# A change to a kernel

A Trainium2 kernel in raw Bass. Each change is traced through the code before it is run; then its result is given, and at the end why.

## The inputs

From the reference program:

~~~python
D_MODEL = 1024
BATCH = 1
SEQ = 1024
DEPTH = 2
DEC_BATCH = 8
DEC_SEQ = 4
PAST_LEN = 8192
PAGE_SIZE = 128
N_EVEN = (DEPTH + 1) // 2
N_ODD = DEPTH // 2
GLA_HEADS = 4
GLA_V_WIDTH = D_MODEL // 2
GLA_DV = GLA_V_WIDTH // GLA_HEADS
GLA_DK = GLA_DV // 2
GLA_K_WIDTH = GLA_HEADS * GLA_DK
GLA_RANK = 16
GLA_TAU = 16.0
GLA_CHUNK = 16
S5_WIDTH = D_MODEL - GLA_V_WIDTH
S5_GROUP = 16
S5_GROUPS = S5_WIDTH // S5_GROUP
S5_STATE = 64
LRU_WIDTH = D_MODEL
LRU_BLOCKS = 8
LRU_BLOCK = LRU_WIDTH // LRU_BLOCKS
LRU_C = 8.0
CONV_WIDTH = 4
D_FF = 4 * D_MODEL
NORM_EPS = 1e-6
EVEN_IN_WIDTH = 2 * GLA_K_WIDTH + 2 * GLA_V_WIDTH + GLA_RANK + S5_WIDTH
kernel_name = 'hybrid_gla_s5_rglru_step'
~~~

The reference program's inputs, by name, type and shape:

~~~text
x_prompt: float32 [1, 1024, 1024]
x_sample: float32 [8, 4, 1024]
state_gla: float32 [1, 8, 4, 64, 128]
state_s5_re: float32 [1, 8, 32, 64]
state_s5_im: float32 [1, 8, 32, 64]
state_lru: float32 [1, 8, 1024]
state_conv: float32 [1, 8, 3, 1024]
norm_mix_even: float32 [1, 1024]
w_in_even: float32 [1, 1024, 2064]
gla_w_a2: float32 [1, 16, 256]
gla_b_a2: float32 [1, 256]
gla_norm: float32 [1, 512]
s5_a_re: float32 [1, 32, 64]
s5_a_im: float32 [1, 32, 64]
s5_log_dt: float32 [1, 32]
s5_b_re: float32 [1, 32, 64, 16]
s5_b_im: float32 [1, 32, 64, 16]
s5_c_re: float32 [1, 32, 16, 64]
s5_c_im: float32 [1, 32, 16, 64]
s5_d: float32 [1, 32, 16]
s5_w_glu: float32 [1, 512, 512]
s5_b_glu: float32 [1, 512]
w_out_even: float32 [1, 1024, 1024]
norm_mix_odd: float32 [1, 1024]
w_in_odd: float32 [1, 1024, 2048]
conv_w: float32 [1, 4, 1024]
conv_b: float32 [1, 1024]
lru_w_r: float32 [1, 8, 128, 128]
lru_b_r: float32 [1, 1024]
lru_w_i: float32 [1, 8, 128, 128]
lru_b_i: float32 [1, 1024]
lru_lam: float32 [1, 1024]
w_out_odd: float32 [1, 1024, 1024]
norm_mlp: float32 [2, 1024]
w_up: float32 [2, 1024, 4096]
w_down: float32 [2, 4096, 1024]
norm_final: float32 [1024]
~~~

## The kernel

This version passes the check below. Parts that the changes do not touch are left out, as marked.

~~~python
from contextlib import ExitStack
import concourse.bass as bass
from concourse import mybir
F32 = mybir.dt.float32
F32R = mybir.dt.float32r
ALU = mybir.AluOpType
ACT = mybir.ActivationFunctionType
P = 128
D = 1024
KT = D // P
SEQ = 1024
NB, NS = 8, 4
T = SEQ + NB * NS
# ... lines 14 to 33 left out
       "count": (360, 488)}
NCST = 488
class Chain:
    def __init__(self, eng, sem):
        self.eng, self.sem, self.n, self.var, self.per = eng, sem, 0, None, 0
    def run(self, ins):
        self.n += 1
        return ins.then_inc(self.sem, 1)
    def value(self):
        return self.n if self.var is None else self.var * self.per + self.n
    def wait(self):
        self.eng.wait_ge(self.sem, self.value())
    def link(self, ins):
        self.run(ins)
        self.wait()
    def loop(self, var, per):
        self.var, self.per, self.first = var, per, self.n
    def end(self, trips):
        assert self.n - self.first == self.per, (self.n - self.first, self.per)
        self.var, self.n = None, self.first + self.per * trips
def index(names):
    return {name: n for n, name in enumerate(names)}
HG = FT // 2
ODD_W = ["xb0", "xb1", "xb2"]
for _n in range(1, KT):
    ODD_W += [f"gate{_n - 1}"] + ([f"xb{_n + 2}"] if _n + 2 < KT else [])
ODD_W.append(f"gate{KT - 1}")
STREAM = index(["u0", "u1", "u2", "u3", "q0", "g0", "q1", "k0", "g1", "k1", "g2", "g3", "alr",
                "v0", "v1", "v2", "v3", "glu0", "glu1"] + [f"ez{j}" for j in range(KT // 2)]
               + [f"eo{j}" for j in range(KT // 2)]
               + ODD_W
               + [f"outo{m}" for m in range(KT)])
NT = len(STREAM)
RAW, SLOTS = 2, 4
POOL_LOADS = 27
ORDER = (6, 7, 4, 5, 2, 3, 0, 1)
UNITS = KT * 3
_odd = ["xb0", "xb1"]
for _n in range(KT):
    if _n < KT - 1:
        _odd += [f"r{_n}", f"gate{_n - 1}" if _n else "xb2", f"i{_n}"] + ([f"xb{_n + 2}"] if 0 < _n < KT - 2 else [])
_odd += [f"gate{KT - 2}", f"r{KT - 1}", f"i{KT - 1}", f"gate{KT - 1}"]
ACC = index(["u0", "u1", "u2", "norm0", "u3", "q0", "g0", "q1", "k0", "g1", "k1", "g2", "g3", "alr",
             "lg0", "v0", "lg1", "v2", "v1", "glu0", "glu1", "glu2", "glu3",
             "head0", "head1", "head2", "head3"] + [f"oute{m}" for m in range(KT)]
            + _odd + [f"outo{m}" for m in range(KT)])
S5R = index(["ab0t", "ab0r", "cd0a", "cd0b", "ab1t", "ab1r", "cd1a", "cd1b", "ef0a", "ef0b", "ab2t", "ab2r",
             "cd2a", "cd2b", "ef1a", "ef1b", "ab3t", "ab3r", "cd3a", "cd3b", "ef2a", "ef2b", "ef3a", "ef3b"])
XW, XB = 528, 264
UNIT = 512
RING_AT = (3584, 0, 3072)
F0, F1 = 1, 0
A11, S1, S2, S4, S3, A12, A22 = range(7)
D_S1, D_S4, D_A11, D_S2, D_S3, D_A22, D_A12 = range(7)
D_BLOCK = ((1, 1), (0, 1), (0, 0), (0, 1), (1, 1), (1, 0), (0, 0))
# ... lines 89 to 95 stand in the diff
LAST_MARK = UP_MARKS + TURN_MARKS * TURNS + UP_MARKS + DOWN_MARKS
LAST_EV = UP_EVS + TURN_EVS * TURNS + UP_EVS + KT
LAST_UNIT = UP_UNITS + TURN_UNITS * TURNS + UP_UNITS + DOWN_UNITS
W_SUMS, H_SUMS = 8, 6
H_COUNT = PAIR_UNITS * TURNS + 4
TURN_SQS, TURN_RELUS = 6, 4
SQ_COUNT, RELU_COUNT = TURN_SQS * TURNS + 4, TURN_RELUS * TURNS + 2
X_PARTS = 28
X_ORDER = (ORDER, tuple(range(KT)))
X_ROWS = ((4, 5, 6, 7, 2, 3, 0, 1), tuple(range(KT)))
PARTS_REST = [(name, i) for i in range(4) for name in ("t2", "b22")] + [(name, i) for name in ("t3", "b21", "n4") for i in range(4)]
PARTS = ([(name, i) for i in range(4) for name in ("b11", "t1")] + PARTS_REST,
         [("b11", 0), ("t1", 0), ("b11", 1), ("t1", 1), ("b11", 2), ("b11", 3), ("t1", 2), ("t1", 3)] + PARTS_REST)
X_COUNT = tuple({part: n + 1 for n, part in enumerate(parts)} for parts in PARTS)
X_SLOT = {part: n for n, part in enumerate(
    [("t1", 2), ("t1", 3)] + [(name, i) for i in range(4) for name in ("t2", "b22")]
    + [("b21", i) for i in range(4)] + [("n4", 0), ("n4", 1)])}
SPLIT = {}
_at = 0
for _name, _n in (("norm0", KT), ("z", 4), ("zg", 4), ("o", 4), ("norm2", KT), ("mix", 8)):
    SPLIT[_name] = _at
    _at += _n
SSQ_N = KT - 1
NSUM = ((0, 0, 512), (1, 512, 1024), (0, 1024, T))
L = 8
NC = SEQ // L
PQ = 4
GQ = 8
NG = 4
CW = NC + 2 * NB
YW = NC + NB
GC = 128
NGC = SEQ // GC
BL = 16
NBL = GC // BL
LR = 96
MAGIC = 1.5 * 2.0 ** 23
CUT12 = 1.5 * 2.0 ** 13
TWO_PI_1, TWO_PI_2 = 6.28125, 0.0019353071795864769
def trunk_kernel(nc, x_t, w_stream, w_mlp, par_d, par5_d, cst_d, w_a2, w_ri, st_gla, odd_lru, odd_conv,
                 y_t, s5_out, lru_out, conv_out, gla_p, gla_s):
    u_scr = nc.dram_tensor("u_scratch", (NG, P, L, CW), F32, kind="Internal").ap()
    y_scr = nc.dram_tensor("y_scratch", (NG, P, GQ, YW), F32, kind="Internal").ap()
    t_scr = nc.dram_tensor("t_scratch", (NG, (2 * L - 1) * 16, P), F32, kind="Internal").ap()
    z_scr = nc.dram_tensor("z_scratch", (NG, P, T), F32, kind="Internal").ap()
    g_scr = nc.dram_tensor("g_scratch", (NG, P, T), F32, kind="Internal").ap()
    xz_scr = nc.dram_tensor("xz_scratch", (KT, P, T), F32, kind="Internal").ap()
    with ExitStack() as ctx:
        def sem(name):
            return ctx.enter_context(nc.semaphore(name))
        def sb(stack, name, shape, dt=F32):
            return stack.enter_context(nc.sbuf_tensor(name, shape, dt))
        with ExitStack() as spare:
            QM1 = sb(spare, "QM1", [P, 2 * T])
            QI1 = sb(spare, "QI1", [P, 2 * SEQ])
# ... lines 151 to 163 left out
        with ExitStack() as spare:
            TH = sb(spare, "TH", [P, 2, T], F32R)
            TR = sb(spare, "TR", [P, 4, XW], F32R)
# ... lines 167 to 217 left out
                S = sb(gla, "S", [P, 2, P])
# ... lines 219 to 221 left out
        X = sb(ctx, "X", [P, KT, T])
# ... lines 223 to 231 left out
        with ExitStack() as area:
            XZ = sb(area, "XZ", [P, 4, XW], F32R)
        XP = sb(ctx, "XP", [P, 3 + SEQ + 7 * NB])
        WRI = sb(ctx, "WRI", [P, 2, 2, P])
        acc = ctx.enter_context(nc.psum_tensor("acc", [P, 2, NCH, 512], F32))
        ms = ctx.enter_context(nc.psum_tensor("ms", [P, 2, 512], F32))
# ... lines 238 to 247 left out
        glb = acc[:, :, :, :].rearrange("p s c n -> p (s c) n")
        SKV = ((5, 1), (0, 3))
        GLB = (3, 4, 5, 0, 1, 2)
        def z_bank(u):
            b = ms[:, 1, :] if u % 2 else glb[:, GLB[4], :] if u < 20 else ms[:, 0, :]
# ... lines 253 to 282 left out
        mark = [sem("mark0"), sem("mark1")]
        evict = [sem("evict0"), sem("evict1")]
# ... lines 285 to 314 left out
            return par[:, PAR[name][0] + n:PAR[name][0] + n + 1]
        def p5c(name):
            return p5[:, PAR5[name][0]:PAR5[name][1]]
        def c_(name):
            return cst[:, CST[name][0]:CST[name][1]]
        def cut(ap):
            return ap.rearrange("p (c n) -> p c n", n=CH)
        def bank(t):
            return acc[:, t % 2, :, 0:CH]
        def cols_of(c):
            return slice(c * CH, (c + 1) * CH)
        def done_wait(eng, name):
            t = ACC[name]
            eng.wait_ge(acc_done[t % 2], t // 2 + 1)
        def read_wait(eng, name):
            t = ACC[name]
            eng.wait_ge(acc_read[t % 2], t // 2 + 1)
        def s5_done_wait(eng, name):
            eng.wait_ge(s5_done, S5R[name] + 1)
        def s5_read_wait(eng, name):
            eng.wait_ge(s5_read, S5R[name] + 1)
        def split_wait(eng, n, per=0):
            eng.wait_ge(w_ready, per + (n + 1))
        def sq_base(r):
            return KT + 4 + KT * (r - 1)
        def sq_row(r, i):
            return 3 if i == 0 else 1 if i == KT - 1 and r % 2 else (i - 1) % 3
        def sq_used(r, i):
            return 5 if i == KT - 1 and r % 2 else 0
        def pieces(x):
            return x.rearrange("p a b -> p (a b)")
        def xs(layer, name, i, part):
            if name == "b11":
                return pieces((HH, HL)[part][:, 2:4, :])[:, i * XW:(i + 1) * XW]
            if name == "t1" and i < 2:
                return XZ[:, 2 * i + part, :]
            if name == "n4" and i > 1:
                return TR[:, 2 * (i - 2) + part, :]
            if name == "t3":
                return pieces((WH, WL)[part][:, :, :])[:, UNIT + i * XW:UNIT + (i + 1) * XW]
            n = X_SLOT[name, i]
            return (XH, XL)[part][:, X_ROWS[layer][n // 2], n % 2 * XW:(n % 2 + 1) * XW]
        def x_temp(name, i):
            n = 2 * i + ("c3", "c2").index(name)
            return pieces(HB[:, 4 * (n // 4):4 * (n // 4) + 2, :])[:, n % 4 * XW:(n % 4 + 1) * XW]
        def ring(w, at):
            at = RING_AT[at] if at < 3 else (at - 2) * UNIT
            return pieces(w[:, :, :])[:, at:at + UNIT]
        def halves(x):
            return x.rearrange("p (a b) -> p a b", a=2)
        RAWS = (WR, WD)
        W_A11, W_A12 = ([w[:, F0, c * UNIT:(c + 1) * UNIT] for w in RAWS] for c in range(2))
        W_A21, W_A22 = ([w[:, F1, c * UNIT:(c + 1) * UNIT] for w in RAWS] for c in range(2))
        W_SUM = (cst[:, :], sum1[:, :])
        D_A11_AT, D_A21_AT = ([w[:, F0, c * UNIT:(c + 1) * UNIT] for w in RAWS] for c in range(2))
# ... lines 370 to 376 stand in the diff
                tuple(pieces(HB[:, u:u + 2, :])[:, 3 * XW:4 * XW] for u in (0, 4))))
        HID_ROW = (TT[:, 0, :], HV0[:, :])
        SN = tuple((h[0][0], h[1][1], h[0][1]) for h in HID)
        SN_OF = tuple((B_X[g], B_Y[g], B_X[g]) for g in range(2))
        REST_H = ((HH[:, 0, :], HL[:, 0, :]), (TH[:, 0, :], TH[:, 1, :]))
        END_H = tuple((HH[:, 2 + u, :], HL[:, 2 + u, :]) for u in range(2))
        def pair_h(part, d):
            return pieces((HH, HL)[part][:, 0:2, :])[:, d % 3 * XW:(d % 3 + 1) * XW]
        def pair_at(d):
            return PAIR_AT[d % 3]
        def pair_mark(d):
            return d // 2 * 5 + (5 if d % 2 else 1)
        def down_bank(m):
            return acc[:, (m + 1) % 2, :, 0:CH]
        def up_source(g, j):
            return (W_A11, W_SUM, W_A11, W_SUM, W_A21, W_A12, W_A22)[j][g]
        def pair_source(d):
            return (W_SUM, W_SUM, D_A11_AT, W_SUM, D_A21_AT, D_A22_AT, D_A12_AT)[d // 2][d % 2]
        def pair_h_source(d):
            p, k = d // 2, d % 2
            return (HID[0][k][1], HID[1][k][1], HID[0][k][0], HID[0][k][1], HID[0][k][0], HID[0][k][1], HID[1][k][0])[p]
        def down_source(g, j):
            return RAWS[g][:, :, 2 * P * j:2 * P * (j + 1)]
        ident, tri = c_("ident"), c_("tri").rearrange("p (i n) -> p i n", i=NBL)
        def VV(q):
            return (VH0, VH1)[(q + 1) % 2][:, 0:2 * PQ * YW].rearrange("p (r q n) -> p r q n", r=2, q=PQ)
        def HV(q):
            return (VH0, VH1)[(q + 1) % 2][:, :].rearrange("p (r q n) -> p r q n", r=2, q=PQ)
        def YR(q):
            return (VH0, VH1)[(q + 1) % 2][:, 0:L * YW].rearrange("p (l n) -> p l n", l=L)
        def GV(q):
            flat = G if q == 0 else UR[:, :, :].rearrange("p l n -> p (l n)")
            return flat[:, 0:2 * PQ * NC].rearrange("p (r q n) -> p r q n", r=2, q=PQ)
        RS0 = TT[:, 1, :]
        RAW_U = (TT[:, 0, :], G[:, 0:T], Q[:, 0, :], Q[:, 1, :])
        YG = G[:, :].rearrange("p (g n) -> p g n", g=GQ)
        ALR = UR[:, :, :].rearrange("p l n -> p (l n)")[0:LR, 0:T]
        block = ctx.enter_context(nc.Block())
        @block.sync
        def _(sp):
            sp.dma_start(par[:, :], par_d).then_inc(par_in, 16)
            for k in range(KT):
                if k == 6:
                    sp.dma_start(p5[:, :], par5_d).then_inc(par5_in, 16)
                sp.dma_start(X0[:, k, :], x_t[k]).then_inc(x_in[k], 16)
            sp.dma_start(cst[:, 0:NCST], cst_d).then_inc(cst_in, 16)
            for half in range(LR // 16):
                sp.dma_start(wa2[16 * half:16 * half + 16, :], w_a2).then_inc(wa2_in, 16)
            def store_u(q):
                sp.wait_ge(ur_done, q + 1)
                sp.dma_start(u_scr[q], UR[:, :, :]).then_inc(u_out, 16)
            def load_u(q):
                sp.wait_ge(u_out, 16 * (q + 1))
                if q >= 2:
                    s5_done_wait(sp, f"ef{q - 2}b")
# ... lines 432 to 514 left out
            for i, k in enumerate(ORDER):
# ... lines 516 to 520 left out
                sp.dma_start(X[:, k, :], xz_scr[k]).then_inc(x_in[k], 16)
# ... lines 522 to 561 left out
            for c in range(NCH):
                for k in range(0, KT, 2):
                    sp.wait_ge(y_ready, c * KT + k + 2)
                    sp.dma_start(y_t.rearrange("k p t -> p k t")[:, k:k + 2, cols_of(c)], X[:, k:k + 2, cols_of(c)])\
# ... lines 566 to 569 left out
        def _(pool):
# ... lines 571 to 577 left out
            def mlp(layer):
                def h_sum(out, a, b, op):
                    return pool.tensor_tensor(out, a, b, op).then_inc(pair_h_sum, 1)
                def turn(i):
                    m, u, h = i * TURN_MARKS + 2 * UP_MARKS, i * TURN_UNITS + 2 * UP_UNITS, i * H_SUMS + H_SUMS * TURNS * layer
                    sq, ready = i * TURN_SQS + SQ_COUNT * layer, i * PAIR_UNITS + H_COUNT * layer
                    def adding(p, q):
                        pool.wait_ge(mark[layer], m + (5 * p + q + 2))
# ... lines 586 to 617 left out
        def _(pe):
# ... lines 619 to 820 left out
            def gla_front(it):
# ... lines 822 to 831 left out
                for i in range(NBL):
                    at, keys = (c * NBL + i) * 2 * BL, (i + 1) * BL
                    last = pe.matmul(glb[0:keys, GLB[b], i * 2 * BL:(i + 1) * 2 * BL], KX[:, b, i * GC:i * GC + keys],
                                     QM[p][:, at:at + 2 * BL], start=True, stop=True)
                last.then_inc(sc_done, 1)
            def gla_back(it):
# ... lines 838 to 841 left out
                if c:
                    pe.wait_ge(s_ready, it)
                    pe.matmul(glb[:, GLB[2 + b], 0:2 * GC], S[:, p, :], QI[p][:, c * 2 * GC:(c + 1) * 2 * GC],
                              start=True, stop=False)
                for e in range(2):
                    h = 2 * p + e
                    last = pe.matmul(glb[:, GLB[2 + b], e * GC:(e + 1) * GC], V[:, c, h * P:(h + 1) * P],
# ... lines 849 to 853 left out
                for e in range(2):
                    h = 2 * p + e
                    last = pe.matmul(glb[64 * e:64 * e + 64, GLB[5], 0:P], KTR[:, b, 64 * e:64 * e + 64],
# ... lines 857 to 872 left out
            def sample_scores():
# ... lines 874 to 877 left out
                for p in range(2):
                    last = pe.matmul(glb[0:32, GLB[0], p * 64:(p + 1) * 64], KN[p][:, SEQ:T], QM[p][:, 2 * SEQ:2 * T],
                                     start=True, stop=True)
                last.then_inc(sm_done, 1)
            def sample_outputs(p):
# ... lines 883 to 886 left out
                for e in range(2):
                    h, at = 2 * p + e, p * 64 + e * 32
                    pe.matmul(glb[:, GLB[2], at:at + 32], vs[:, h * P:(h + 1) * P], SC[0:32, 0, at:at + 32],
                              start=(h == 0), stop=False, skip_group_check=True)
                two = glb[:, GLB[2], p * 64:(p + 1) * 64].rearrange("p (e n) -> p e n", e=2)
# ... lines 892 to 896 left out
            def sample_states(p):
                pe.wait_ge(smk_ready, p + 1)
                pe.wait_ge(s_ready, 2 * NGC)
                for s in range(NB):
                    for e in range(2):
                        h = 2 * p + e
                        last = pe.matmul(glb[64 * e:64 * e + 64, GLB[SKV[p][s // 4]], (s % 4) * P:(s % 4 + 1) * P],
# ... lines 904 to 929 left out
            for h in range(4):
                t = ACC[f"head{h}"]
                pe.wait_ge(sq_done, KT + h + 1)
                claim(t)
                for c in range(NCH):
                    last = mm(acc[:, t % 2, c, 0:CH], ones[:, :], TT[:, h % 2, cols_of(c)], True, True)
                last.then_inc(acc_done[t % 2], 1)
                if h == 1:
                    for u in range(20, 23):
                        z_unit(u)
            z_unit(23)
            def first_outputs():
                n, t = STREAM["eo0"], ACC["oute0"]
                split_wait(pe, n)
                for pair in ((0, 1), (2, 3)):
                    for j in range(2):
                        if pair[0] == 0:
                            claim(t + j)
                        for k in pair:
                            if j == 0:
                                pe.wait_ge(xl_done, SPLIT["o"] + k + 1)
                            for c in range(NCH):
                                for i, (w, x) in enumerate(PASSES):
                                    last = mm(acc[:, (t + j) % 2, c, 0:CH],
                                              w[:, n % SLOTS, j * 512 + k * P:j * 512 + (k + 1) * P],
                                              XOPS[x](k)[:, cols_of(c)], k == 0 and i == 0, k == 3 and i == 2)
                        if pair[1] == 3:
                            last.then_inc(acc_done[(t + j) % 2], 1)
            first_outputs()
            for j in range(2, KT):
                n, t, last = STREAM["eo0"] + j // 2, ACC[f"oute{j}"], j == KT - 1
                split_wait(pe, n)
                claim(t)
                product(t, lambda k: n % SLOTS, lambda k: (j % 2) * 512 + k * P, XOPS, ks=(2, 3, 0, 1) if last else range(4),
                        free=last)
            def norm_row(r):
                pe.wait_ge(ssq_add, SSQ_N * r)
                for b, lo, hi in NORMS:
                    pe.matmul(b[:, 0:hi - lo], ones[:, :], TT[:, 3, lo:hi], start=True, stop=True).then_inc(sum_done, 1)
            def mlp(layer, r):
                def segment(out, at, name, start, stop, first, norms=None):
                    for h in range(2):
                        for i in range(4):
                            if first and h == 0:
                                pe.wait_ge(xs_ready, X_PARTS * layer + X_COUNT[layer][name, i])
                            hi, lo = (halves(xs(layer, name, i, part)) for part in range(2))
                            for j, (w, x) in enumerate(((WH, hi), (WH, lo), (WL, hi))):
                                last = pe.matmul(out[:, h, :], ring(w, at)[:, i * P:(i + 1) * P], x[:, h, :],
                                                 start=start and i == 0 and j == 0, stop=stop and i == 3 and j == 2,
                                                 skip_group_check=True)
                    last.then_inc(mark[layer], 1)
                def up(g, units, evs, snaps, first=False):
                    def at(j):
                        pe.wait_ge(u_ready[layer], units + (j + 1))
                        return UP_AT[g][j]
                    def snapped(n):
                        pe.wait_ge(snap, 3 * HG * layer + snaps + n)
                    if not first:
                        pe.wait_ge(evict[layer], evs - (2 if g else 3))
                    segment(B_X[g], at(A11), "b11", True, False, first)
                    if first:
                        read_wait(pe, "oute6" if layer == 0 else "outo6")
                        read_wait(pe, "oute7" if layer == 0 else "outo7")
                    elif not g:
                        pe.wait_ge(evict[layer], evs)
                    segment(B_Y[g], at(S1), "t1", True, False, first)
                    snapped(1)
                    segment(B_X[g], at(S2), "t2", False, False, first)
                    if first:
                        norm_row(r)
                    snapped(2)
                    segment(B_Y[g], at(S4), "b22", False, True, first)
                    snapped(3)
                    segment(B_X[g], at(S3), "t3", False, False, first)
                    if first:
                        pe.wait_ge(sum_read, 3 * (r - 1) + 1)
                    if g:
                        pe.wait_ge(evict[layer], evs - 1)
                    segment(B_Z[g], at(A12), "b21", True, True, first)
                    pe.wait_ge(evict[layer], evs + 2)
                    segment(B_X[g], at(A22), "n4", False, True, first)
                def pair(units, evs, hiddens):
                    for d in range(PAIR_UNITS):
                        p, k = d // 2, d % 2
                        pe.wait_ge(u_ready[layer], units + (d + 1))
                        pe.wait_ge(h_ready, hiddens + (H_COUNT * layer + d + 1))
                        high, low = (halves(pair_h(part, d)) for part in range(2))
                        at = pair_at(d)
# ... lines 1018 to 1024 stand in the diff
                                for j, (w, x) in enumerate(((WH, high), (WH, low), (WL, high))):
                                    last = pe.matmul(B_PAIR[q][:, h, :], ring(w, at)[:, q * P:(q + 1) * P], x[:, h, :],
                                                     start=p in (D_S1, D_A11, D_A12) and k == 0 and j == 0,
                                                     stop=p in (D_S4, D_A22, D_A12) and k == 1 and j == 2,
                                                     skip_group_check=True)
                            if k == 1 or q == 3:
                                last.then_inc(mark[layer], 1)
                def down_weight(w, spots, m, k):
                    at = (1 - k) * 2 * P + m % 2 * P
                    return ring(w, spots[m // 2])[:, at:at + P]
                def down(spots, units, evs, hiddens, rows):
                    pe.wait_ge(h_ready, H_COUNT * layer + hiddens)
                    for m in range(KT):
                        if m % 2 == 0:
                            pe.wait_ge(u_ready[layer], units + (m // 2 + 1))
                        pe.wait_ge(evict[layer], evs(m))
                        for k in range(2):
                            high, low = rows[k]
                            for c in range(NCH):
                                for i, (w, h) in enumerate(((WH, high), (WH, low), (WL, high))):
                                    last = mm(down_bank(m)[:, c, :], down_weight(w, spots, m, k), h[:, cols_of(c)],
                                              k == 0 and i == 0, k == 1 and i == 2)
                        last.then_inc(mark[layer], 1)
                def first_sum():
                    pe.wait_ge(fin_add, SSQ_N)
                    mm(ms[:, 0, 0:CH], ones[:, :], TT[:, 3, cols_of(0)], True, True).then_inc(sum_done, 1)
                def add_square(q):
                    c, m = q // KT, q % KT
                    pe.wait_ge(fin_sq, q + 1)
                    if q == 2 * KT:
                        pe.wait_ge(sum_read, 10)
                    mm(ms[:, c % 2, 0:CH], ones[:, :], TT[:, m % 4, cols_of(c)], m == 0, m == KT - 1)\
                        .then_inc(sum_done if m == KT - 1 else fin_used, 1)
                def last_down(spots):
                    pe.wait_ge(h_ready, H_COUNT * layer + H_COUNT)
                    for c in range(NCH):
                        for m in range(KT):
                            q = c * KT + m
                            b = q % 6
                            if q in (0, 2, 4, 6):
                                pe.wait_ge(u_ready[layer], LAST_UNIT + q // 2 + 1)
                            if q in (0, 3):
                                pe.wait_ge(evict[layer], LAST_EV - (q == 0))
                            if q >= 6:
                                pe.wait_ge(fin_read, q - 5)
                            for k in range(2):
                                for i, (w, h) in enumerate(((WH, HH), (WH, HL), (WL, HH))):
                                    last = mm(acc[:, 1 - b // 3, b % 3, 0:CH], down_weight(w, spots, m, k), h[:, 2 + k, cols_of(c)],
                                              k == 0 and i == 0, k == 1 and i == 2)
                            last.then_inc(fin_done, 1)
                            if q == KT + 3:
                                first_sum()
                            if q >= KT + 4:
                                add_square(q - 4)
                    for q in range(NCH * KT - 4, NCH * KT):
# ... lines 1080 to 1085 left out
                with pe.Fori(0, TURNS) as i:
                    units, evs, snaps = i * TURN_UNITS + UP_UNITS, i * TURN_EVS + UP_EVS, i * 6 + 3
                    up(1, units, evs, snaps)
                    pair(units + UP_UNITS, evs + ODD_EVS, i * PAIR_UNITS)
                    up(0, units + (UP_UNITS + PAIR_UNITS), evs + (ODD_EVS + PAIR_EVS), snaps + 3)
                units, evs = TURNS * TURN_UNITS + UP_UNITS, TURNS * TURN_EVS + UP_EVS
                up(1, units, evs, TURNS * 6 + 3)
                down(REST_AT, units + UP_UNITS, lambda m: evs + (3 if m == 0 else 4 if m == 1 else UP_EVS + m - 1),
# ... lines 1094 to 1109 left out
            pe.wait_ge(evict[0], LAST_EV + KT - 1)
            project("xb0", "xb0", xn=SPLIT["norm2"])
            pe.wait_ge(evict[0], LAST_EV + KT)
# ... lines 1113 to 1134 left out
        def _(act):
# ... lines 1136 to 1168 left out
            def square(r, i, k):
                if i >= 4:
                    act.wait_ge(ssq_add, SSQ_N * (r - 1) + max(i - 3, sq_used(r, i)))
                act.activation(TT[:, sq_row(r, i), :], X[:, k, :], ACT.Square).then_inc(sq_done, 1)
# ... lines 1173 to 1177 left out
            def up_hi(layer, g, j, free, raws, sums):
                if free is not None:
                    act.wait_ge(mark[layer], free)
# ... lines 1181 to 1187 left out
            def pair_hi(layer, d, free, raws, sums, again):
                p, k = d // 2, d % 2
                act.wait_ge(mark[layer], free)
# ... lines 1191 to 1200 left out
            def pair_h_hi(layer, d, free, sq, sums, t1s):
                p, k = d // 2, d % 2
                if d >= 3:
                    act.wait_ge(mark[layer], free)
# ... lines 1205 to 1215 left out
            def down_hi(layer, g, j, at, free, raws):
                act.wait_ge(mark[layer], free)
# ... lines 1218 to 1220 left out
            def x_split(r):
# ... lines 1222 to 1231 left out
                def plain(name, i, k, c):
                    if name != "b11":
                        free_row(X_SLOT[name, i])
                    act.activation(xs(layer, name, i, 0), X[:, k, c * XW:(c + 1) * XW], ACT.Identity, scale=p_col(G_NORM[r], k))\
# ... lines 1236 to 1248 left out
                def scaled(i):
                    act.activation(x_temp("c2", i), X[:, order[i], XW:2 * XW], ACT.Identity, scale=p_col(G_NORM[r], order[i]))\
# ... lines 1251 to 1267 left out
            def snapshot(layer, g, n, after):
                act.wait_ge(mark[layer], after)
# ... lines 1270 to 1327 left out
            def residual(r):
                def x_hi(i, k):
                    act.activation(XH[:, k, :], X[:, k, :], ACT.Identity, scale=p_col(G_NORM[r], k)).then_inc(xh_done, 1)
                act.preload_act_table_set(ROOTS)
                for m in range(KT):
                    act.wait_ge(evict[0], LAST_EV + m + 1)
# ... lines 1334 to 1339 left out
                    if m == 4:
                        act.wait_ge(mark[0], LAST_MARK + 4)
                        hi(POOL_LOADS + 1)
                act.wait_ge(mark[0], LAST_MARK + KT)
# ... lines 1344 to 1351 left out
            def last_norm():
# ... lines 1353 to 1360 left out
                for c in range(NCH):
                    for m in range(KT):
# ... lines 1363 to 1369 left out
                        act.activation(TT[:, row, cols_of(c)], X[:, m, cols_of(c)], ACT.Square).then_inc(fin_sq, 1)
# ... lines 1371 to 1582 left out
            for it in range(2 * NGC):
# ... lines 1584 to 1587 left out
                act.activation(Q[:, p, c * GC:(c + 1) * GC], glb[:, GLB[2 + b], 0:GC], ACT.Copy)
                act.activation(K[:, p, c * GC:(c + 1) * GC], glb[:, GLB[2 + b], GC:2 * GC], ACT.Copy).then_inc(o_read, 1)
# ... lines 1590 to 1600 left out
            four = glb[:, GLB[2], 0:128].rearrange("p (a e n) -> p a e n", a=2, e=2)
# ... lines 1602 to 1628 left out
            def mlp(layer):
                def squared(g, u, relus, evs):
# ... lines 1631 to 1633 left out
                    else:
                        act.wait_ge(evict[layer], evs)
# ... lines 1636 to 1640 left out
                def block_squared(u, c, relus, evs=None):
                    if evs is None:
                        act.wait_ge(t_ready, RELU_COUNT * layer + relus)
                    else:
                        act.wait_ge(evict[layer], evs)
# ... lines 1646 to 1651 left out
                def end_hi(u):
                    act.wait_ge(h_sq, SQ_COUNT * layer + SQ_COUNT - 1 + u)
                    if u:
                        act.activation(END_H[1][0][:, 0:XW], HID[1][1][0], ACT.Copy)
                        act.activation(END_H[1][0][:, XW:2 * XW], HID[1][1][1], ACT.Copy).then_inc(h_hi, 1)
# ... lines 1657 to 1665 left out
                def turn(i):
                    m, sums, raws = i * TURN_MARKS + UP_MARKS, i * 8 + 4, i * 32
                    units, sq, w, h = m + UP_MARKS, i * TURN_SQS, i * W_SUMS, i * H_SUMS
# ... lines 1669 to 1712 left out
                    e, up_raws = units + PAIR_MARKS, raws + 48
# ... lines 1714 to 1727 left out
                m, sums, raws = TURNS * TURN_MARKS + UP_MARKS, TURNS * 8 + 4, TURNS * 32
# ... lines 1729 to 1829 left out
        def _(dve):
            step = Chain(dve, dve_step)
            link = step.link
            def tt(out, a, b, op):
                return dve.tensor_tensor(out, a, b, op)
# ... lines 1835 to 2207 left out
            for m in range(4):
# ... lines 2209 to 2212 left out
                if m == 2:
                    dve.memset(glb[:, GLB[0]:GLB[1] + 1, 0:2 * GC], 0.0).then_inc(sc_zero, 1)
# ... lines 2215 to 2218 left out
            def mask_scores(it):
# ... lines 2220 to 2223 left out
                tt(SC[:, b, :].rearrange("p (e i n) -> p i e n", e=2, n=BL),
                   glb[:, GLB[b], 0:2 * GC].rearrange("p (i e n) -> p i e n", e=2, n=BL),
# ... lines 2226 to 2236 left out
            for it in range(2 * NGC):
# ... lines 2238 to 2246 left out
                if c == 0:
                    dve.tensor_copy(S[:, p, :], glb[:, GLB[5], 0:P]).then_inc(s_ready, 1)
                else:
                    dve.wait_ge(s_ready, it)
                    stt(S[:, p, :], S[:, p, :], gs[p][:, 4, c:c + 1], glb[:, GLB[5], 0:P], ALU.mult, ALU.add)\
# ... lines 2252 to 2267 left out
            tt(SC[0:32, 0, 0:128].rearrange("p (e n) -> p e n", e=4), glb[0:32, GLB[0], 0:128].rearrange("p (e n) -> p e n", e=4),
# ... lines 2269 to 2280 left out
            for p in range(2):
                dve.wait_ge(skv_done, p + 1)
                for b in range(2):
                    half = SS[p][:, 4 * b:4 * b + 4, :]
                    tt(half, half, glb[:, GLB[SKV[p][b]], :].rearrange("p (s n) -> p s n", s=4), ALU.add).then_inc(sst_ready, 1)
# ... lines 2286 to 2317 left out
            def add_to_residual(m, t, per5=0, before=None):
# ... lines 2319 to 2321 left out
                tt(cut(X[:, m, :]), cut(X[:, m, :]), bank(t), ALU.add).then_inc(acc_read[t % 2], 1)
# ... lines 2323 to 2347 left out
            def x_rests(r):
# ... lines 2349 to 2358 left out
                def x(i, c):
                    return X[:, order[i], c * XW:(c + 1) * XW]
# ... lines 2361 to 2442 left out
            def residual(r):
                def x_lo(i):
                    dve.wait_ge(xh_done, SPLIT[f"norm{r}"] + i + 1)
                    stt(XL[:, i, :], X[:, i, :], p_col(G_NORM[r], i), XH[:, i, :].bitcast(F32), ALU.mult, ALU.subtract)\
                        .then_inc(xl_done, 1)
                dve.wait_ge(evict[0], LAST_EV)
                for m in range(KT):
                    dve.wait_ge(mark[0], LAST_MARK + m + 1)
                    tt(cut(X[:, m, :]), cut(X[:, m, :]), down_bank(m), ALU.add).then_inc(evict[0], 1)
# ... lines 2452 to 2458 left out
                        lo_w(POOL_LOADS + 1)
                x_lo(KT - 1)
                sum_square(r, KT - 2)
                sum_square(r, KT - 1)
                lo_w(POOL_LOADS + 2)
                lo_w(POOL_LOADS + 3)
            def mlp(layer):
                r = 2 * layer + 1
                def relu(out, x, columns):
                    return stt(out, x, 0.0, columns, ALU.max, ALU.mult)
                def c12(g, m, n):
                    dve.wait_ge(snap, 3 * HG * layer + n + 3)
                    dve.wait_ge(mark[layer], m + 4)
                    tt(halves(HID[g][0][1]), halves(HID[g][0][1]), B_Y[g], ALU.add).then_inc(evict[layer], 1)
                def c22(g, m):
                    dve.wait_ge(mark[layer], m + 5)
                    tt(halves(HID[g][1][1]), halves(HID[g][1][1]), B_X[g], ALU.add).then_inc(evict[layer], 1)
                def c11(g, m):
                    dve.wait_ge(mark[layer], m + 6)
                    tt(halves(HID[g][0][0]), halves(HID[g][0][0]), B_Z[g], ALU.add).then_inc(evict[layer], 1)
                def first_relu(g, e):
                    dve.wait_ge(evict[layer], e + 3)
                    relu(HID_ROW[g], HID_ROW[g], RS[:, :]).then_inc(t_ready, 1)
                def block_relu(u, c, e=None):
                    if e is not None:
                        dve.wait_ge(evict[layer], e)
                    relu(HID[1][u][c], HID[1][u][c], RS[:, c * XW:(c + 1) * XW]).then_inc(t_ready, 1)
                def c21_relu(m):
                    dve.wait_ge(mark[layer], m + 7)
                    relu(halves(HID[1][1][0]), B_X[1], halves(RS[:, 0:XW])).then_inc(evict[layer], 1)
                def second_relu(g, m):
                    dve.wait_ge(mark[layer], m + 7)
                    relu(halves(HID[g][1][0]), B_X[g], halves(RS[:, 0:XW])).then_inc(evict[layer], 1)
                    relu(HID[g][1][1], HID[g][1][1], RS[:, XW:2 * XW]).then_inc(evict[layer], 1)
                def rest_lo(u):
                    dve.wait_ge(h_hi, H_COUNT * layer + H_COUNT - 3 + u)
                    tt(REST_H[u][1], TT[:, u, :], REST_H[u][0].bitcast(F32), ALU.subtract).then_inc(h_ready, 1)
                def end_lo(u):
                    dve.wait_ge(h_hi, H_COUNT * layer + H_COUNT - 1 + u)
                    high, low = END_H[u]
                    if u:
                        tt(low[:, 0:XW], HID[1][1][0], high[:, 0:XW].bitcast(F32), ALU.subtract)
                        tt(low[:, XW:2 * XW], HID[1][1][1], high[:, XW:2 * XW].bitcast(F32), ALU.subtract).then_inc(h_ready, 1)
                    else:
                        tt(low, HV0[:, :], high.bitcast(F32), ALU.subtract).then_inc(h_ready, 1)
                def turn(i):
                    m, e, n, u = i * TURN_MARKS + UP_MARKS, i * TURN_EVS + UP_EVS, i * 6 + 3, i * TURN_UNITS + UP_UNITS
                    sums, raws, hs = i * 8 + 4, i * 32, i * PAIR_UNITS + H_COUNT * layer
                    def w_lo(d):
                        unit_lo(layer, pair_at(d), u + (UP_UNITS + d + 1), pair_source(d))
                    def x_lo(d):
                        dve.wait_ge(h_hi, hs + (d + 1))
                        tt(pair_h(1, d), pair_h_source(d), pair_h(0, d).bitcast(F32), ALU.subtract).then_inc(h_ready, 1)
                    def add(p, q):
                        dve.wait_ge(mark[layer], m + (UP_MARKS + 5 * p + q + 2))
# ... lines 2514 to 2519 stand in the diff
                    def s1_sum(k):
                        for f in (F0, F1):
                            dve.wait_ge(raw_in[k][f], 16 * HG * layer + raws + 32)
                        w_sum(W_SUM[k], D_A21_AT[k], D_A22_AT[k], ALU.add)
                    def s3_sum(k):
                        w_sum(D_A21_AT[k], D_A11_AT[k], D_A21_AT[k], ALU.subtract)
                    def s2_s4_sums(k):
                        dve.wait_ge(u_ready[layer], u + (UP_UNITS + k + 1))
                        w_sum(W_SUM[k], W_SUM[k], D_A11_AT[k], ALU.subtract)
                        dve.wait_ge(pair_w_sum, ws + (6 if k else 3))
                        w_sum(W_SUM[k], D_A12_AT[k], W_SUM[k], ALU.subtract)
                    second_relu(0, m - UP_MARKS)
                    up_lo(layer, 1, S1, u + 2)
                    up_lo(layer, 1, S2, u + 3)
                    up_sum(layer, 1, S4, sums, None, u + 2)
                    up_lo(layer, 1, S4, u + 4)
                    for k in range(2):
                        dve.wait_ge(h_sq, SQ_COUNT * layer + i * TURN_SQS + (k + 1))
                        tt(HID[0][k][1], HID[0][k][1], HID[0][k][0], ALU.subtract).then_inc(pair_t1, 1)
                    up_lo(layer, 1, S3, u + 5)
                    s1_sum(0)
                    s3_sum(0)
                    up_lo(layer, 1, A12, u + 6)
                    c12(1, m, n)
                    up_lo(layer, 1, A22, u + 7)
                    block_relu(0, 1, e + 1)
                    c22(1, m)
                    w_lo(0)
                    x_lo(0)
                    block_relu(1, 1, e + 2)
                    s2_s4_sums(0)
                    c11(1, m)
                    s1_sum(1)
                    w_lo(1)
                    x_lo(1)
                    c21_relu(m)
                    s2_s4_sums(1)
# ... lines 2557 to 2564 stand in the diff
                        x_lo(2 * p + 1)
                        if p == 1:
                            s3_sum(1)
# ... lines 2568 to 2583 stand in the diff
                    up_lo(layer, 0, S2, u + 24)
                    up_sum(layer, 0, S4, sums + 4, None, u + 23)
                    up_lo(layer, 0, S4, u + 25)
                    up_lo(layer, 0, S3, u + 26)
                    up_lo(layer, 0, A12, u + 27)
                    c12(0, m + (UP_MARKS + PAIR_MARKS), n + 3)
                    c22(0, m + (UP_MARKS + PAIR_MARKS))
                    up_lo(layer, 0, A22, u + 28)
                    up_sum(layer, 1, S1, sums + 8, raws + 48)
                    up_lo(layer, 1, A11, u + 29)
                    up_sum(layer, 1, S3, sums + 8)
                    up_sum(layer, 1, S2, sums + 8)
                    c11(0, m + (UP_MARKS + PAIR_MARKS))
                    first_relu(0, e + (ODD_EVS + PAIR_EVS))
                n4 = x_rests(r)[-1]
                c12(0, 0, 0)
                c22(0, 0)
                up_lo(layer, 0, A22, 7)
                for i in range(4):
                    n4(i)
                up_sum(layer, 1, S1, 4, 16)
                up_lo(layer, 1, A11, 8)
                up_sum(layer, 1, S3, 4)
                up_sum(layer, 1, S2, 4)
                c11(0, 0)
                dve.wait_ge(rs_ready, 1 + 2 * layer)
                first_relu(0, 0)
                with dve.Fori(0, TURNS) as i:
                    turn(i)
                m, e, n, u = TURNS * TURN_MARKS + UP_MARKS, TURNS * TURN_EVS + UP_EVS, TURNS * 6 + 3, TURNS * TURN_UNITS + UP_UNITS
                sums = TURNS * 8 + 4
                def add(k):
                    dve.wait_ge(mark[layer], m + (UP_MARKS + k + 1))
                    tt(cut(X[:, k, :]), cut(X[:, k, :]), down_bank(k), ALU.add).then_inc(evict[layer], 1)
                second_relu(0, m - UP_MARKS)
                up_lo(layer, 1, S1, u + 2)
                up_lo(layer, 1, S2, u + 3)
                up_sum(layer, 1, S4, sums, None, u + 2)
                up_lo(layer, 1, S4, u + 4)
                rest_lo(0)
                up_lo(layer, 1, S3, u + 5)
                up_lo(layer, 1, A12, u + 6)
                rest_lo(1)
                c12(1, m, n)
                c22(1, m)
                up_lo(layer, 1, A22, u + 7)
                unit_lo(layer, REST_AT[0], u + 8, down_source(0, 0))
                c11(1, m)
                first_relu(1, e)
                unit_lo(layer, REST_AT[1], u + 9, down_source(0, 1))
                second_relu(1, m)
                unit_lo(layer, REST_AT[2], u + 10, down_source(0, 2))
                add(0)
                add(1)
                end_lo(0)
# ... lines 2639 to 2650 left out
            def last_norm():
                def scale(c, k):
                    row = X[:, k, cols_of(c)]
                    stt(row, row, p_col("g_final", k), RS[:, cols_of(c)], ALU.mult, ALU.mult).then_inc(y_ready, 1)
                dve.wait_ge(evict[1], LAST_EV)
                for c in range(NCH):
                    for m in range(KT):
# ... lines 2658 to 2660 left out
                        tt(X[:, m, cols_of(c)], X[:, m, cols_of(c)], acc[:, 1 - b // 3, b % 3, 0:CH], ALU.add)\
# ... lines 2662 to 2862 left out
~~~

## The check

Each version is built for the chip and then run in the instruction-level simulator with its race detector on. The run must end, and the outputs must be finite and agree with the reference within bounds. A version can fail by a data race, a semaphore race, a deadlock, NaN or inf, wrong values, a read of memory that it has not written, or a refusal by the build. The simulator fills memory that was never written with NaN and refuses most reads of bytes that still belong to an earlier tile.

## Change 1, to the kernel above

~~~diff
--- before.py
+++ after.py
@@ -89,7 +89,7 @@
 UP_AT = ((0, 1, 2, 0, 1, 2, 1), (0, 1, 2, 0, 1, 2, 0))
 PAIR_AT, REST_AT, END_AT = (1, 2, 0), (1, 2, 0, 1), (3, 4, 5, 6)
 UP_MARKS, UP_EVS, UP_UNITS, DOWN_MARKS, DOWN_UNITS = 7, 5, 7, KT, 4
-PAIR_MARKS, PAIR_EVS, PAIR_UNITS = 35, 28, 14
+PAIR_MARKS, PAIR_EVS, PAIR_UNITS = 35, 21, 14
 ODD_EVS = 4
 TURNS = HG // 2 - 1
 TURN_MARKS, TURN_EVS, TURN_UNITS = 2 * UP_MARKS + PAIR_MARKS, UP_EVS + ODD_EVS + PAIR_EVS, 2 * UP_UNITS + PAIR_UNITS
@@ -370,7 +370,7 @@
         D_A12_AT, D_A22_AT = ([w[:, F1, c * UNIT:(c + 1) * UNIT] for w in RAWS] for c in range(2))
         B_MS, B_01, B_23, B_45 = ms[:, :, 0:XB], glb[:, 0:2, 0:XB], glb[:, 2:4, 0:XB], glb[:, 4:6, 0:XB]
         B_X, B_Y, B_Z = (B_MS, B_01), (B_01, B_45), (B_45, B_MS)
-        B_PAIR = (B_MS, B_45, B_23, B_01)
+        B_PAIR, B_MID = (B_MS, B_23, B_45, B_01), glb[:, 2:6, 0:XB].rearrange("p (q h) n -> p q h n", q=2)
         NORMS = ((glb[:, 4, XB:XB + 32], 1024, T), (glb[:, 2, :], 0, 512), (glb[:, 3, :], 512, 1024))
         HID = (tuple(tuple(TT[:, u, c * XW:(c + 1) * XW] for c in range(2)) for u in range(2)),
                (tuple(HV0[:, c * XW:(c + 1) * XW] for c in range(2)),
@@ -1018,7 +1018,7 @@
                         for q in range(4):
                             if k == 0:
                                 if p:
-                                    pe.wait_ge(evict[layer], evs + (4 * (p - 1) + q + 1))
+                                    pe.wait_ge(evict[layer], evs + (3 * (p - 1) + (1, 2, 2, 3)[q]))
                                 elif q in (0, 3):
                                     pe.wait_ge(evict[layer], evs - (0 if q else 1))
                             for h in range(2):
@@ -2514,6 +2514,11 @@
                         a, c = D_BLOCK[p]
                         x = halves(X[:, 4 * a + q, c * XW:(c + 1) * XW])
                         tt(x, x, B_PAIR[q], ALU.add).then_inc(evict[layer], 1)
+                    def add_mid(p):
+                        dve.wait_ge(mark[layer], m + (UP_MARKS + 5 * p + 4))
+                        a, c = D_BLOCK[p]
+                        x = X[:, 4 * a + 1:4 * a + 3, c * XW:(c + 1) * XW].rearrange("p q (h n) -> p q h n", h=2)
+                        tt(x, x, B_MID, ALU.add).then_inc(evict[layer], 1)
                     ws = i * W_SUMS + W_SUMS * TURNS * layer
                     def w_sum(out, a, b, op):
                         tt(out, a, b, op).then_inc(pair_w_sum, 1)
@@ -2557,8 +2562,7 @@
                     w_lo(2)
                     x_lo(2)
                     add(0, 0)
-                    add(0, 1)
-                    add(0, 2)
+                    add_mid(0)
                     add(0, 3)
                     for p in range(1, 6):
                         w_lo(2 * p + 1)
@@ -2568,16 +2572,16 @@
                             block_relu(0, 0)
                         w_lo(2 * p + 2)
                         x_lo(2 * p + 2)
-                        for q in range(4):
-                            add(p, q)
+                        add(p, 0)
+                        add_mid(p)
+                        add(p, 3)
                     w_lo(13)
                     x_lo(13)
                     up_sum(layer, 0, S1, sums + 4, raws + 48)
                     up_lo(layer, 0, A11, u + 22)
                     add(6, 0)
-                    add(6, 1)
                     up_lo(layer, 0, S1, u + 23)
-                    add(6, 2)
+                    add_mid(6)
                     add(6, 3)
                     up_sum(layer, 0, S3, sums + 4)
                     up_sum(layer, 0, S2, sums + 4)
~~~

### Trace

1. The diff, hunk by hunk.
   - `PAIR_EVS` goes 28 to 21. `TURN_EVS` follows (5+4+21 = 30), and so does `LAST_EV`.
   - `B_PAIR` becomes `(B_MS, B_23, B_45, B_01)`, so the banks of q=1 and q=2 are exchanged. New `B_MID` views glb banks 2..5 as (q, h, n).
   - PE `pair`: the evict wait becomes `evs + (3 * (p - 1) + (1, 2, 2, 3)[q])`.
   - DVE: new `add_mid(p)` waits for mark +5p+4, adds two X rows, and increments `evict` once.
   - DVE p=0: `add(0,1)` and `add(0,2)` become `add_mid(0)`.
   - DVE p=1..5: `add(p,0)`, `add_mid(p)`, `add(p,3)`.
   - DVE p=6: `add(6,1)` goes, and `add_mid(6)` stands after `up_lo(layer, 0, S1, u + 23)`.

2. Shapes of `add_mid`. `glb` is "p (s c) n" with six banks. `glb[:, 2:6, 0:XB]` has 4 banks of 264 fp32, and `(q h)` with q=2 gives q=0 as banks 2,3 (`B_23`) and q=1 as banks 4,5 (`B_45`). These are `B_PAIR[1]` and `B_PAIR[2]`. The X operand is rows 4a+1 and 4a+2, columns c*528 to c*528+528, split into two halves of 264. Both operands have one partition dim and three free dims of 2, 2, 264. One input is PSUM and the other SBUF, with an fp32 SBUF output, which VectorE may do. Each element still receives its own block, so the mapping holds.

3. Does `add_mid` wait for both producers? In `pair`, each p marks once at k=0 (q=3) and four times at k=1 (q=0..3). The k=1, q mark is number 5p+q+2. `add_mid` waits `m + (UP_MARKS + 5 * p + 4)`, which is q=2 of k=1. Matmuls complete in program order on TensorE, so q=1 has landed too. While `add_mid` reads banks 2..5, PE may write q=3 (`B_01`, banks 0,1) and then next p, k=0, q=0 (`B_MS`). Next p's q=1 is held by an evict wait, tested next.

4. PE waits inside `pair`, E denoting its `evs`. DVE's increments: p=0 gives E+1 (q0), E+2 (mid), E+3 (q3). At p=1, PE waits E+1, E+2, E+2, E+3, matching q0, mid, mid, q3 of p=0. At p=3 it waits E+7, E+8, E+8, E+9, the three increments of p=2. At p=6 it waits E+16, E+17, E+17, E+18, those of p=5. Every reuse inside the pair is covered by these values.

5. Entry to the pair. `E` is up's `evs + ODD_EVS`. DVE's odd up increments are `c12` (1, reads B_45), `c22` (2, reads B_01), `c11` (3, reads B_MS), `c21_relu` (4, reads B_01). At p=0, q=0 on `B_MS` waits E-1, which is `c11`; q=3 on `B_01` waits E, which is `c21_relu`. q=1 is now `B_23`, which non-first ups do not write, and q=2 is `B_45`, whose last reader `c12` lies behind `pe.wait_ge(evict[layer], evs + 2)` ahead of the "n4" segment. The exchange is sound at entry.

6. Total count. Seven p's with three increments make 21 = `PAIR_EVS`. A turn has 4 odd evictions, 21, then `c12(0)`, `c22(0)`, `c11(0)`, and two in the next `second_relu(0)`: 30 in all. Later bases agree, so no wait goes unmet from the printed counts.

7. Exit from the pair: which waits count backwards from the end? The next PE code is `up(0, ..., evs + (ODD_EVS + PAIR_EVS), snaps + 3)`, so its `evs` is E+21. It is not `first`, so it runs `pe.wait_ge(evict[layer], evs - (2 if g else 3))` with g=0: a wait for E+18. Then `segment(B_X[g], at(A11), "b11", True, False, first)` writes `B_X[0]` = `B_MS`.
   - Before the change, p=6 evictions were E+25 (q0), E+26, E+27, E+28. The base was E+28, and minus 3 gave E+25, exactly `add(6, 0)`, the reader of `B_MS`.
   - Now they are E+19 (q0), E+20 (mid), E+21 (q3). E+18 is `add(5, 3)`. The wait no longer covers `add(6, 0)`, which reads `B_PAIR[0]` = `B_MS`.

8. Does another wait close that? PE passed E+18 already in `pair` at p=6, q=3, so the up's evict wait is empty. The other wait is in `at(A11)`: `u_ready >= units + 1`, that is u+22 in DVE's numbering. The DVE call for it is `up_lo(layer, 0, A11, u + 22)`, which stands before `add(6, 0)`. The bodies of `up_lo` and of the unit helper are left out, but the matching numbers show it serves this unit, and it is issued ahead of the add. It cannot report the add's completion. The `xs_ready` wait applies only with `first`. `elif not g: pe.wait_ge(evict[layer], evs)` comes after the A11 segment.

9. The interleaving in the first turn. PE issues p=6, k=1, q=0..3 with marks 32..35 of the pair, then goes into A11 with E+18 and u+22 met. DVE, after `up_lo(A11)`, waits only for mark +32 and reads `B_MS`. Nothing orders this read with A11's `start=True` matmuls into the same two banks. PE may write them while `add(6, 0)` reads, or before it starts, which replaces the A12 block sums with up data. The Trainium skill's PSUM page says that a TensorE write and a VectorE access in one bank and quadrant at once raise a collision.

10. The rest of up(0). The S1 segment on `B_01` waits E+21, which covers `add(6, 3)`. `B_Z[0]` = `B_45` comes later, behind the same wait, so `add_mid(6)` is covered. For up(1), g=1 waits `evs - 2`, which is `c11(0)` of the even up; those counts are not altered. ACT's evict waits within the turn are left out and cannot be judged.

11. Weighing. Shapes, marks, totals and waits inside the pair hold. The fault is the unchanged offset 3 in `up`, which meant the four-eviction tail of the pair and now stops one short, at `add(5, 3)`. The missing order exists in every turn, first in turn 0 of layer 0. The race detector should report PE's write of `B_MS` against DVE's read in `add(6, 0)` before values are compared. Forecast: a data race on the `ms` banks.

Verdict before the run: it fails with a data race (chance of passing: 4 in 100).

### Result

The version failed with a data race.

~~~text
PsumBankConflict: PSUM bank conflict (core 0): PE WRITE(ms) and the earlier DVE READ(ms) both use PSUM bank 6, partitions 0-31, and nothing orders them: the earlier instruction is DVE instruction #639 and engine PE is only synchronized with DVE instructions through #638.
Prior Instruction I-12020 : DVE TensorTensor wait:S[mark0]>=R[DVE_tmp_12017] out=[dt.float32@X_set:[[8448, 128], [1, 528]]] in=[dt.float32@X_set:[[8448, 128], [1, 528]], dt.float32@ms_set:[[1024, 128], [512, 2], [1, 264]]] op=AluOpType.add  update:S[evict0]++1
Current Instruction I-4522 :  PE Matmult wait:S[u_ready0]>=R[PE_tmp_4519] out=[dt.float32@ms_set:[[1024, 128], [1, 264]]] in=[dt.float32r@HH_set+2112:[[4224, 128], [1, 264]], dt.float32r@WH_set+3584:[[4096, 128], [1, 128]]] start_tensor_calc=True stop_tensor_calc=False tile_size=(128, 128) tile_position=(0, 0) 
~~~

## Trying a fix

Steps 7 to 9 found this fault. The DVE read of `ms`, #639, is `add(6, 0)`; the PE write is the A11 segment (`HH`+2112, `WH`+3584) of `up(0, ...)`. Its wait `evs - 3` must become `evs - 2`, E+19; `up(1, ...)` already uses 2.

~~~diff
--- before.py
+++ after.py
@@ -986,5 +986,5 @@
                         pe.wait_ge(snap, 3 * HG * layer + snaps + n)
                     if not first:
-                        pe.wait_ge(evict[layer], evs - (2 if g else 3))
+                        pe.wait_ge(evict[layer], evs - 2)
                     segment(B_X[g], at(A11), "b11", True, False, first)
                     if first:
~~~

With `evs` at E+21 the wait asks for E+19, the increment of `add(6, 0)`, before A11 overwrites `B_MS`. DVE reaches that add without needing A11, so no deadlock arises. The wait of `up(1, ...)` keeps its value, and E+21 still guards banks 0, 1, 4 and 5. What remains is a left-out wait on `evict`, on ACT for instance, that counts back across the pair with a literal; that risk is small. Chance of passing: 91 in 100.

The patched version passed the check.

The run confirms that `evs - 2` supplies the order that A11 lacked and that no left-out wait fails the check; the patched version was not run on a chip. The patch cures the fault and keeps all of the change. It gives up only A11 starting before `add(6, 0)` has finished, an overlap that was the fault itself.

## Why change 1 failed

The rule that decides the case is in the code: a wait counted back from the end of a phase must reach the last reader of the bank about to be overwritten, unless something else orders that reader before the write. Before the change the pair ended in four single adds, so 28 - 3 = 25 was exactly `add(6, 0)`.

A chip would be exposed to harm (not run): by the Trainium skill's PSUM page, simultaneous access to one bank and quadrant is a collision with wrong data, and an early `start=True` write overwrites unread sums.

The trace in hindsight. Step 7 decided it, with the offset that the change left alone. Step 8 ruled out `u_ready` by the call order, though the bodies of `up_lo` and the unit helper are left out; the run bears that reading out. The shape, mark and total counts in steps 2 to 6 recount correctly. Step 10 left ACT's evict waits open, because their lines are left out; the patched version shows that they fail nothing in the check.

To carry over. When several semaphore increments are merged into one, recompute every wait whose count falls among or after them, and above all those that count backwards from the new total, including those in neighbouring phases, and name the reader that each one now reaches.
